# A change to a kernel

A Trainium2 kernel in raw Bass. Each change is traced through the code before it is run; then its result is given, and at the end why.

## The inputs

From the reference program:

~~~python
D_MODEL = 1024
BATCH = 1
SEQ = 512
DEPTH = 2
N_A_LAYERS = DEPTH // 2
N_B_LAYERS = DEPTH - N_A_LAYERS
NORM_EPS = 1e-6
RWKV_HEAD = 64
RWKV_HEADS = D_MODEL // RWKV_HEAD
DECAY_LORA = max(32, int(round(1.8 * (D_MODEL ** 0.5) / 32)) * 32)
AAA_LORA = max(32, int(round(1.8 * (D_MODEL ** 0.5) / 32)) * 32)
GATE_LORA = max(32, int(round(0.6 * (D_MODEL ** 0.8) / 32)) * 32)
GN_EPS = RWKV_HEAD * 1e-5
N_SHIFT_MIX = 6
DIL_PATTERNS = ((128, 1), (512, 4), (2048, 16))
N_DIL_GROUPS = len(DIL_PATTERNS)
DIL_HEADS = 8
DIL_HEAD_DIM = 64
Q_WIDTH = N_DIL_GROUPS * DIL_HEADS * DIL_HEAD_DIM
ATTN_OUT_WIDTH = DIL_HEADS * DIL_HEAD_DIM
N_EXPERT_GROUPS = 4
EXPERTS_PER_GROUP = 4
N_EXPERTS = N_EXPERT_GROUPS * EXPERTS_PER_GROUP
TOP_K_INNER = 2
EXPERT_HIDDEN = D_MODEL // 2
kernel_name = "yoco_rwkv7_dilated_hmoe"
~~~

The reference program's inputs, by name, type and shape:

~~~text
x: float32 [1, 512, 1024]
norm_mix_g: float32 [2, 1024]
norm_ffn_g: float32 [2, 1024]
rwkv_mu: float32 [1, 6, 1024]
rwkv_w_r: float32 [1, 1024, 1024]
rwkv_w_k: float32 [1, 1024, 1024]
rwkv_w_v: float32 [1, 1024, 1024]
rwkv_w0: float32 [1, 1024]
rwkv_w1: float32 [1, 1024, 64]
rwkv_w2: float32 [1, 64, 1024]
rwkv_a0: float32 [1, 1024]
rwkv_a1: float32 [1, 1024, 64]
rwkv_a2: float32 [1, 64, 1024]
rwkv_g1: float32 [1, 1024, 160]
rwkv_g2: float32 [1, 160, 1024]
rwkv_k_k: float32 [1, 1024]
rwkv_k_a: float32 [1, 1024]
rwkv_r_k: float32 [1, 16, 64]
rwkv_ln_w: float32 [1, 1024]
rwkv_ln_b: float32 [1, 1024]
rwkv_w_o: float32 [1, 1024, 1024]
kv_norm_g: float32 [1024]
w_kv: float32 [1024, 3072]
attn_w_q: float32 [1, 1024, 1536]
attn_w_o: float32 [1, 512, 1024]
moe_w_grp: float32 [2, 1024, 4]
moe_b_grp: float32 [2, 4]
moe_w_exp: float32 [2, 1024, 16]
moe_b_exp: float32 [2, 16]
moe_w_gate: float32 [2, 16, 1024, 512]
moe_w_up: float32 [2, 16, 1024, 512]
moe_w_down: float32 [2, 16, 512, 1024]
final_norm_g: float32 [1024]
~~~

## The kernel

This version passes the check below. Parts that the changes do not touch are left out, as marked.

~~~python
import concourse.bass as bass
from concourse import mybir
from contextlib import ExitStack
fp32 = mybir.dt.float32
i32 = mybir.dt.int32
fp32r = mybir.dt.float32r
ALU = mybir.AluOpType
ACT = mybir.ActivationFunctionType
AX = mybir.AxisListType
P = 128
T = 512
D = 1024
J = T // P
KT = D // P
HD = 64
H = D // HD
LORA = 64
GLORA = 160
C = 64
# ... lines 20 to 27 left out
        self.eng, self.sem, self.base, self.n = eng, sem, 0, 0
# ... lines 29 to 32 left out
    def wait(self):
        self.eng.wait_ge(self.sem, self.base + self.n)
# ... lines 35 to 38 left out
        self.before, self.per = self.base + self.n, per
# ... lines 40 to 59 left out
def rwkv_project(nc, io, g, rw):
    with Scope(nc, "project") as s:
# ... lines 62 to 83 left out
        bank = g["bank"]
# ... lines 85 to 100 left out
        def _(sp):
# ... lines 102 to 109 left out
            for at, src in rows:
                sp.dma_start(parrow[at:at + src.shape[0], :], src).then_inc(par_in, 16)
# ... lines 112 to 140 left out
        def _(pe):
# ... lines 142 to 157 left out
            for i, (name, mu) in enumerate(order):
# ... lines 159 to 164 left out
                if name == "g":
                    pe.wait_ge(lora_g, 48)
                    for m, (lo, n) in enumerate([(0, P), (P, GLORA - P)]):
                        b = begin(u)
                        for kt in range(KT):
                            mix(kt)
                            last = nc.tensor.matmul(b[0:n, :], g1[:, kt, lo:lo + n], x[:, kt, :], start=kt == 0, stop=kt == KT - 1)
# ... lines 172 to 306 left out
def rwkv_operands(nc, io, g, rw):
    with Scope(nc, "operands") as s:
# ... lines 309 to 312 left out
        bank = g["bank"]
# ... lines 314 to 317 left out
        def _(dve):
            ch = Chain(dve, order)
            par = g["par"]
            ch.inc(nc.vector.memset(reset[:, :], 1.0))
            ch.wait()
            ch.inc(nc.vector.memset(reset[:, 0:T:C], 0.0))
            nc.vector.tensor_scalar(omk[:, :], par[:, KA_:KA_ + KT], -1.0, 1.0, ALU.mult, ALU.add).then_inc(small, 1)
            for i in range(2):
                nc.vector.tensor_scalar(hsel[:, :, i], par[:, RK_:RK_ + KT], g["blockones"][:, HD * i:HD * i + 1], None, ALU.mult).then_inc(small, 1)
            for m in range(KT):
                nc.vector.tensor_scalar(n[:, m, :], k[:, m, :], par[:, KK_ + m:KK_ + m + 1], None, ALU.mult).then_inc(n_ok, 1)
            ch.wait()
            for m in range(KT):
                nc.vector.tensor_tensor_scan(e1[:, m, :], reset[:, :], w[:, m, :], 0.0, ALU.mult, ALU.add).then_inc(cs_ok, 1)
            for m in range(KT):
                dve.wait_ge(cs_ok, m + 1)
                nc.vector.tensor_tensor(w[:, m, :], e1[:, m, :], w[:, m, :], ALU.subtract).then_inc(ex_ok, 1)
            for m in range(KT):
                dve.wait_ge(root_ok, m + 1)
                ch.link(nc.vector.tensor_scalar(e2[:, m, :], e2[:, m, :], 1e-12, None, ALU.max))
                ch.link(nc.vector.reciprocal(e2[:, m, :], e2[:, m, :]))
                nc.vector.tensor_tensor(n[:, m, :], n[:, m, :], e2[:, m, :], ALU.mult).then_inc(nn_ok, 1)
            dve.wait_ge(sum_ok, KT)
            dve.wait_ge(small, 3)
            for m in range(KT):
                nc.vector.tensor_scalar(tmp[:, m, :], a[:, m, :], par[:, KA_ + m:KA_ + m + 1], omk[:, m:m + 1], ALU.mult, ALU.add).then_inc(rate_ok, 1)
            for m in range(KT):
                dve.wait_ge(rate_ok, m + 1)
                dve.wait_ge(n_ok, m + 1)
                nc.vector.tensor_tensor(k[:, m, :], k[:, m, :], tmp[:, m, :], ALU.mult).then_inc(k_ok, 1)
            for m in range(KT):
                dve.wait_ge(k_ok, m + 1)
                nc.vector.tensor_tensor(tmp[:, m, :], r[:, m, :], k[:, m, :], ALU.mult).then_inc(rk_ok, 1)
            for m in range(KT):
                dve.wait_ge(nn_ok, m + 1)
                last = nc.vector.scalar_tensor_tensor(out=a[:, m, :], in0=n[:, m, :], scalar=-1.0, in1=a[:, m, :], op0=ALU.mult, op1=ALU.mult)
            dve.wait_ge(bonus_mm, 1)
            nc.vector.tensor_copy(g["bonus"][:, :, :], bank[0][:, 0:J * H].rearrange("p (j h) -> p j h", j=J))
            dve.wait_ge(exp_ok, 3)
            for i in range(2):
                nc.vector.tensor_copy(rw["pc"][:, :, KT * i:KT * i + KT].rearrange("p c m -> p m c"), e1[HD * i:HD * i + HD, :, C - 1:T:C])
        @block.scalar
        def _(act):
            for m in range(KT):
                act.wait_ge(n_ok, m + 1)
                nc.scalar.activation(tmp[:, m, :], n[:, m, :], ACT.Square).then_inc(sq_ok, 1)
            for m in range(KT):
                act.wait_ge(sum_ok, m + 1)
                nc.scalar.activation(e2[:, m, :], bank[m][:, :], ACT.Sqrt).then_inc(root_ok, 1)
            act.wait_ge(ex_ok, KT)
            nc.scalar.activation(w[:, :, :], w[:, :, :], ACT.Exp, scale=DECAY).then_inc(exp_ok, 1)
            act.wait_ge(nn_ok, KT)
            nc.scalar.activation(e2[:, :, :], e1[:, :, :], ACT.Exp, scale=-DECAY).then_inc(exp_ok, 1)
            act.wait_ge(exp_ok, 2)
            nc.scalar.activation(e1[:, :, :], e1[:, :, :], ACT.Exp, scale=DECAY).then_inc(exp_ok, 1)
        @block.tensor
        def _(pe):
            for m in range(KT):
                pe.wait_ge(sq_ok, m + 1)
                nc.tensor.matmul(bank[m][:, :], g["blockones"][:, :], tmp[:, m, :], start=True, stop=True).then_inc(sum_ok, 1)
            pe.wait_ge(root_ok, KT)
            pe.wait_ge(small, 3)
            for m in range(KT):
                pe.wait_ge(rk_ok, m + 1)
                for j in range(J):
                    last = nc.tensor.matmul(bank[0][:, H * j + 2 * m:H * j + 2 * m + 2], tmp[:, m, j:T:J], hsel[:, m, :], start=True, stop=True)
            last.then_inc(bonus_mm, 1)
def rwkv_chunks(nc, io, g, rw):
    PAIRS, GP = H // 2, 4
    with Scope(nc, "chunks") as s:
        r, k, w, a, n, e1, e2, tmp = (rw[x] for x in ["r", "k", "w", "a", "n", "e1", "e2", "tmp"])
        tf = tmp[:, :, :].rearrange("p a b -> p (a b)")
        AR, BK, BKS = (tf[:, 1024 * i:1024 * i + 1024].rearrange("p (m x t) -> p m x t", m=KT, x=2) for i in range(3))
        first = s.sb("first", [P, H, 2 * C])
        second = s.sb("second", [P, H, 2 * C])
        nq = s.sb("nq", [P, PAIRS, 2, C])
        nt = s.sb("nt", [P, PAIRS, C])
        be = s.sb("be", [P, PAIRS, 2, C])
        n_diag, t_diag, q_diag = (s.sb(x, [P, PAIRS, 2 * C]) for x in ["n_diag", "t_diag", "q_diag"])
        sv = s.sb("sv", [P, H, HD])
        zv = s.sb("zv", [P, H, HD])
# ... lines 399 to 405 stand in the diff
        heads = lambda b: slice(b, H, 2)
        half = lambda b: slice(C * b, C * b + C)
# ... lines 408 to 417 stand in the diff
        @block.sync
        def _(sp):
            for x in ["v_in", "y_st"]:
                sp.sem_inc(sem[x], 1)
            with sp.Fori(0, NC) as c:
                wait = waiter(sp, c)
                wait("o2_done", 2, 0)
                src = io["v_dram"][bass.ds(c * C, C), :]
                sp.dma_start(sv[C:P, :, :].rearrange("p h v -> p (h v)"), src).then_inc(sem["v_in"], 16)
                sp.dma_start(zv[C:P, :, :].rearrange("p h v -> p (h v)"), src).then_inc(sem["v_in"], 16)
                wait("so_ev", 4, 4)
                sp.dma_start(io["y_dram"][bass.ds(c * C, C), :], ybuf[C:P, :, :].rearrange("p h v -> p (h v)")).then_inc(sem["y_st"], 16)
            sp.wait_ge(sem["y_st"], 16 * NC + 1)
        @block.gpsimd
        def _(pool):
            for x in ["ar_ok", "bk_ok", "bks_ok", "lh_ok", "q_ok", "dec_ok"]:
                pool.sem_inc(sem[x], 1)
            nc.gpsimd.memset(sv[0:C, :, :], 0.0).then_inc(setup, 1)
            pool.wait_ge(setup, 1)
            nc.gpsimd.memset(second[C:P, :, C:2 * C], 0.0).then_inc(setup, 1)
            pool.wait_ge(setup, 2)
            with pool.Fori(0, NC) as c:
                wait = waiter(pool, c)
                wait("t_done", 2, 0)
                wait("n_done", 2, 0)
                pool.sem_inc(turn, 1)
                at = bass.ds(c * C, C)
                nc.gpsimd.tensor_tensor(BK[:, :, 0, :], a[:, :, at], e2[:, :, at], ALU.mult).then_inc(sem["bk_ok"], 1)
                nc.gpsimd.tensor_tensor(BK[:, :, 1, :], k[:, :, at], e2[:, :, at], ALU.mult).then_inc(sem["bk_ok"], 1)
                last_decay = e1[:, :, bass.ds(c * C + (C - 1), 1)].to_broadcast([P, KT, C])
                for i in range(2):
                    wait("bk_ok", 2, i + 1)
                    pool.sem_inc(turn, 1)
                    nc.gpsimd.tensor_tensor(BKS[:, :, i, :], BK[:, :, i, :], last_decay, ALU.mult).then_inc(sem["bks_ok"], 1)
                wait("lh_ok", 2, 0)
                pool.sem_inc(turn, 1)
                nc.gpsimd.tensor_tensor(AR[:, :, 0, :], n[:, :, at], w[:, :, at], ALU.mult).then_inc(sem["ar_ok"], 1)
                nc.gpsimd.tensor_tensor(AR[:, :, 1, :], r[:, :, at], e1[:, :, at], ALU.mult).then_inc(sem["ar_ok"], 1)
                wait("ar_ok", 2, 2)
                wait("o1_done", 2, 0)
                for i in range(2):
                    pool.sem_inc(turn, 1)
                    nc.gpsimd.tensor_copy(first[0:C, 8 * i:8 * i + 8, :], AR[half(i), :, :, :].rearrange("p m x t -> p m (x t)")).then_inc(sem["lh_ok"], 1)
                    wait("lh_ok", 2, i + 1)
                wait("so_ev", 4, 0)
                for i in range(2):
                    pool.sem_inc(turn, 1)
                    nc.gpsimd.tensor_tensor(decayed[:, i::2, :], sv[0:C, i::2, :],
                                            rw["pc"][:, bass.ds(c, 1), KT * i:KT * i + KT].rearrange("p a (m x) -> p (a m) x", x=1).to_broadcast([C, KT, HD]),
                                            ALU.mult).then_inc(sem["dec_ok"], 1)
                    wait("dec_ok", 2, i + 1)
                wait("ne_ok", 2, 2)
                for gr in range(2):
                    nc.gpsimd.tensor_tensor(nq[:, pairs(gr), 1, :], nq[:, pairs(gr), 0, :], spread(g["ident2"][:, :], GP), ALU.add).then_inc(sem["q_ok"], 1)
        @block.scalar
        def _(act):
            for x in ["te_ok", "td_ok", "nd_ok", "nt_ev", "z_ev", "fe_ev_a"]:
                act.sem_inc(sem[x], 1)
            act.wait_ge(zeroed, 3)
            with act.Fori(0, NC) as c:
                wait = waiter(act, c)
                for b in range(2):
                    wait("t_done", 2, b + 1)
                    src = bank[6 + b][:, :].rearrange("p (m r k) -> p m r k", m=GP, r=2)
                    for par in range(2):
# ... lines 483 to 497 stand in the diff
                            nc.scalar.activation(nt[:, pairs(gr), :], src, ACT.Copy).then_inc(sem["nt_ev"], 1)
                for b in range(2):
                    wait("o1_done", 2, b + 1)
                    nc.scalar.activation(zv[0:C, heads(b), :], bank[4 + b][0:C, :].rearrange("p (h v) -> p h v", h=8), ACT.Copy).then_inc(sem["z_ev"], 1)
                for gr in range(2):
                    wait("fe_done", 2, gr + 1)
# ... lines 504 to 510 stand in the diff
                nc.vector.memset(t[:, :, :], 0.0).then_inc(zeroed, 1)
            dve.wait_ge(zeroed, 3)
            with dve.Fori(0, NC) as c:
                wait = waiter(dve, c)
# ... lines 515 to 544 stand in the diff
                    nc.vector.tensor_copy(ybuf[C:P, heads(b), :], bank[4 + b][C:P, :].rearrange("p (h v) -> p h v", h=8)).then_inc(sem["yp_ev"], 1)
                for gr in range(2):
                    wait("fe_done", 2, gr + 1)
                    nc.vector.tensor_copy(second[0:C, GP * gr:GP * gr + GP, :], bank[gr][0:C, :].rearrange("p (h x) -> p h x", h=GP)).then_inc(sem["fe_ev_d"], 1)
                wait("dec_ok", 2, 2)
                wait("yp_ev", 2, 2)
                for b in range(2):
                    wait("o2_done", 2, b + 1)
                    o = bank[4 + b][:, :].rearrange("p (h v) -> p h v", h=8)
                    nc.vector.tensor_tensor(sv[0:C, heads(b), :], o[0:C, :, :], decayed[:, heads(b), :], ALU.add).then_inc(sem["so_ev"], 1)
# ... lines 555 to 561 stand in the diff
            head = lambda place: (2 * place, 0) if place < 8 else (2 * (place - 8) + 1, 1)
            flat = lambda t: t.rearrange("p x t -> p (x t)")
            with pe.Fori(0, NC) as c:
                wait = waiter(pe, c)
                wait("bks_ok", 2, 2)
                wait("te_ok", 8, 0)
                for m in range(KT):
                    ins = nc.tensor.transpose(bank[6 + m // 4][:, 128 * (m % 4):128 * (m % 4) + 128], flat(BKS[:, m, :, :]), g["ident"][:, :])
                    if m % 4 == 3:
                        ins.then_inc(sem["t_done"], 1)
                wait("ar_ok", 2, 2)
                wait("bk_ok", 2, 2)
                wait("fe_ev_d", 2, 0)
                wait("fe_ev_a", 2, 0)
                for q in QUARTERS:
                    for place in range(GP * q, GP * q + GP):
                        h, par = head(place)
                        ins = nc.tensor.matmul(bank[q][:, 128 * (place % 4):128 * (place % 4) + 128],
                                               flat(BK[half(par), h // 2, :, :]), flat(AR[half(par), h // 2, :, :]), start=True, stop=True)
                    ins.then_inc(sem["mm_done"], 1)
                wait("so_ev", 4, 0)
                pe.sem_inc(turn, 1)
                for place in range(H):
                    h, par = head(place)
                    ins = nc.tensor.matmul(bank[4 + place // 8][0:C, C * (place % 8):C * (place % 8) + C],
                                           AR[half(par), h // 2, 0, :], BK[half(par), h // 2, 0, :], start=True, stop=True)
                    if place % 8 == 7:
                        ins.then_inc(sem["n_done"], 1)
# ... lines 590 to 614 stand in the diff
                    ins.then_inc(sem["o1_done"], 1)
                wait("te_ok", 8, 8)
                for gr in range(2):
                    wait("nq_ev", NQ_PER, nq_after(5, gr))
                    for i in range(GP):
                        ins = nc.tensor.matmul(bank[gr][:, 128 * i:128 * i + 128], q_diag[:, GP * gr + i, :], flat(be[:, GP * gr + i, :, :]), start=True, stop=True)
                    ins.then_inc(sem["fe_done"], 1)
                for b in range(2):
                    wait("z_ev", 2, b + 1)
                    wait("yp_ev", 2, b + 1)
                    wait("fe_ev_a" if b else "fe_ev_d", 2, 2)
                    for i in range(8):
                        ins = nc.tensor.matmul(bank[4 + b][:, HD * i:HD * i + HD], second[:, 8 * b + i, :], zv[:, 2 * i + b, :], start=True, stop=True)
                    ins.then_inc(sem["o2_done"], 1)
def rwkv_finish(nc, io, g, rw):
    h = g["h"]
    with Scope(nc, "finish") as s:
        big = lambda x: rw[x][:, :, :].rearrange("p a b -> p (a b)").rearrange("p (j d) -> p j d", j=J)
        y, v, gate, sq, zT = big("r"), big("k"), big("w"), big("a"), rw["n"]
        ring = [rw[x][:, :, :] for x in ["e1", "e2"]]
        lnw, lnb = (rw["tmp"][:, 2 * i:2 * i + 2, :].rearrange("p a b -> p (a b)") for i in range(2))
        mu = s.sb("mu", [P, J, H])
        var = s.sb("var", [P, J, H])
        bank = g["bank"]
        y_in, vg_in, h_in, wo_in, order, mu_ok, cent_ok, sq_ok, var_ok, root_ok = map(
            s.sem, ["y_in", "vg_in", "h_in", "wo_in", "order", "mu_ok", "cent_ok", "sq_ok", "var_ok", "root_ok"])
        rstd_ok, normed, z_ok, tr, ev_a, ev_d, o_done, h_ok, pool_order, ln_in = map(
            s.sem, ["rstd_ok", "normed", "z_ok", "tr", "ev_a", "ev_d", "o_done", "h_ok", "pool_order", "ln_in"])
        wide = lambda t, j: t[:, j, :].rearrange("p (h x) -> p h x", x=1).to_broadcast([P, H, HD])
        split = lambda t, j: t[:, j, :].rearrange("p (h x) -> p h x", h=H)
        block = s.enter_context(nc.Block())
        @block.sync
        def _(sp):
            tiles = lambda d: d.rearrange("(p j) d -> p j d", j=J)
            sp.dma_start(y, tiles(io["y_dram"])).then_inc(y_in, 16)
            sp.dma_start(v, tiles(io["v_dram"])).then_inc(vg_in, 16)
            sp.dma_start(gate, tiles(io["g_dram"])).then_inc(vg_in, 16)
            sp.dma_start(lnw, io["rwkv_ln_w"].to_broadcast([P, D])).then_inc(ln_in, 16)
            sp.dma_start(lnb, io["rwkv_ln_b"].to_broadcast([P, D])).then_inc(ln_in, 16)
            for i in range(2):
                sp.dma_start(ring[i], io["rwkv_w_o"][0, :, 512 * i:512 * i + 512].rearrange("(k p) n -> p k n", p=P)).then_inc(wo_in, 16)
            sp.dma_start(h[:, :, :], tiles(io["x"][0])).then_inc(h_in, 16)
        @block.vector
        def _(dve):
            dve.wait_ge(y_in, 16)
            ch = Chain(dve, order)
            for j in range(J):
                nc.vector.tensor_reduce(out=mu[:, j, :], in_=split(y, j), axis=AX.X, op=ALU.add).then_inc(mu_ok, 1)
            for j in range(J):
                dve.wait_ge(mu_ok, j + 1)
                ch.link(nc.vector.tensor_scalar(mu[:, j, :], mu[:, j, :], 1.0 / HD, None, ALU.mult))
                nc.vector.tensor_tensor(split(y, j), split(y, j), wide(mu, j), ALU.subtract).then_inc(cent_ok, 1)
            dve.wait_ge(vg_in, 32)
            for j in range(J):
                ch.inc(nc.vector.tensor_tensor(split(v, j), split(v, j), wide(g["bonus"], j), ALU.mult))
            for j in range(J):
                dve.wait_ge(sq_ok, j + 1)
                nc.vector.tensor_reduce(out=var[:, j, :], in_=split(sq, j), axis=AX.X, op=ALU.add).then_inc(var_ok, 1)
                dve.wait_ge(root_ok, j + 1)
                nc.vector.reciprocal(var[:, j, :], var[:, j, :]).then_inc(rstd_ok, 1)
            ch.wait()
            for j in range(J):
                dve.wait_ge(normed, j + 1)
                ch.link(nc.vector.tensor_tensor(y[:, j, :], y[:, j, :], v[:, j, :], ALU.add))
                nc.vector.tensor_tensor(y[:, j, :], y[:, j, :], gate[:, j, :], ALU.mult).then_inc(z_ok, 1)
            for kt in range(1, KT, 2):
                dve.wait_ge(tr, kt + 1)
                nc.vector.tensor_copy(zT[:, kt, :], bank[kt][:, :]).then_inc(ev_d, 1)
            dve.wait_ge(h_in, 16)
            for u in range(2 * J):
                dve.wait_ge(o_done, u + 1)
                hh = h[:, u // 2, 512 * (u % 2):512 * (u % 2) + 512]
                nc.vector.tensor_tensor(hh, bank[u][:, :], hh, ALU.add).then_inc(h_ok, 1)
        @block.gpsimd
        def _(pool):
            ch = Chain(pool, pool_order)
            pool.wait_ge(ln_in, 32)
            for j in range(J):
                pool.wait_ge(rstd_ok, j + 1)
                ch.link(nc.gpsimd.tensor_tensor(split(y, j), split(y, j), wide(var, j), ALU.mult))
# ... lines 695 to 721 left out
def moe(nc, io, g, layer):
    h, bank = g["h"], g["bank"]
    NE, NG, EG = 16, 4, 4
# ... lines 725 to 727 left out
    with Scope(nc, f"moe{layer}") as s:
# ... lines 729 to 793 left out
        def product(pe, m, n, slot, b, hi, lo, k0, begin, end):
            pe.wait_ge(m["split_ok"], n + 7)
            wh, wl = (w[slot % SPLITS][:, :].rearrange("p (k n) -> p k n", k=4) for w in (whi, wlo))
            for k in range(4):
                nc.tensor.matmul(bank[b][:, :], hi[:, k0 + k, :], wh[:, k, :], start=begin and k == 0, stop=False)
                nc.tensor.matmul(bank[b][:, :], hi[:, k0 + k, :], wl[:, k, :], start=False, stop=False)
                ins = nc.tensor.matmul(bank[b][:, :], lo[:, k0 + k, :], wh[:, k, :], start=False, stop=end and k == 3)
# ... lines 801 to 880 left out
        def _(sp):
# ... lines 882 to 888 left out
            def load_round(e, x):
                first = isinstance(e, int) and e == 0
                todo = [("gate", 0, e), ("gate", 1, e)] + ([] if first else [("down", 0, e - 1), ("down", 1, e - 1)]) + [("up", 0, e), ("up", 1, e)]
# ... lines 892 to 945 left out
        def _(act):
# ... lines 947 to 964 left out
            def round_(e, x):
                first, last = (isinstance(e, int) and e == v for v in (0, NE - 1))
                todo = ([] if first else [piece(e, x, k) for k in (4, 5)]) + [piece(e + 1, 1 - x, k) for k in range(2 if last else 4)]
                hi = lambda: split_hi(act, main, *todo.pop(0))
                if not first:
                    act_hidden(act, main, e - 1)
                    hi()
                act_gate(act, main, e, piece(e, x, 1)[0])
                hi()
                if not first:
                    act_output(act, main, e - 1, 0, piece(e, x, 2)[0])
                    hi()
# ... lines 977 to 980 left out
                while todo:
                    hi()
# ... lines 983 to 1002 left out
        def _(dve):
# ... lines 1004 to 1023 left out
            gm, psum, m1, m2, top, dd = v4[0], v4[1], v4[2], v4[3], v4[4], v4[5]
            reduce(gm[:, :], gl, ALU.max)
            V.tensor_tensor(v16[0][:, :, :], gl, over(gm), ALU.subtract).then_inc(gs_ok, 1)
            def first_equal(out, vals, m):
                tt(out[:, :, :], vals, over(m), ALU.is_equal)
                tt(out[:, :, :], out[:, :, :], g["down4"][:, :].rearrange("p (x n) -> p x n", x=1).to_broadcast([P, J, 4]), ALU.mult)
                reduce(top[:, :], out[:, :, :], ALU.max)
                tt(out[:, :, :], out[:, :, :], over(top), ALU.is_equal)
# ... lines 1032 to 1077 left out
            def round_(e, x):
                first, last = (isinstance(e, int) and e == v for v in (0, NE - 1))
                todo = ([] if first else [piece(e, x, k) for k in (4, 5)]) + [piece(e + 1, 1 - x, k) for k in range(2 if last else 4)]
                lo = lambda: split_lo(dve, main, *todo.pop(0)[:2])
                if not first:
                    dve_hidden(dve, main, e - 1)
                    lo()
                    lo()
                lo()
                if not last:
                    dve_tokens(dve, main, e + 1, 1 - x)
                while len(todo) > 1:
                    lo()
                dve_up(dve, main, e, piece(e, x, 3 if first else 5)[0])
                lo()
# ... lines 1093 to 1103 left out
            for j in range(J):
                dve.wait_ge(comb_in[j], 32)
                for k in range(2):
                    src = (xn if k == 0 else xnT2)[:, j, :]
                    V.scalar_tensor_tensor(out=h[:, j, :], in0=src, scalar=wgt[:, k, j:j + 1], in1=h[:, j, :], op0=ALU.mult, op1=ALU.add).then_inc(comb_ok, 1)
                    dve.wait_ge(comb_ok, 2 * j + k + 1)
        @block.tensor
        def _(pe):
# ... lines 1112 to 1131 left out
            def round_(e, x):
                first, last = (isinstance(e, int) and e == v for v in (0, NE - 1))
                k = iter(range(6))
                at = lambda: piece(e, x, next(k))[:2]
                pe_gate(pe, main, e, x, 0, *at())
                if not first:
                    pe_hidden(pe, main, e - 1)
                pe_gate(pe, main, e, x, 1, *at())
                if not first:
                    for half in range(2):
                        pe_down(pe, main, e - 1, half, *at())
                if not last:
                    pe_tokens(pe, main, e + 1)
                for half in range(2):
                    pe_up(pe, main, e, x, half, *at())
# ... lines 1147 to 1162 left out
def attention(nc, io, g):
    h, bank = g["h"], g["bank"]
# ... lines 1165 to 1168 left out
    with Scope(nc, "attn") as s:
# ... lines 1170 to 1179 left out
        mask = [s.sb("mask0", [P, J, T]), s.sb("mask1", [P, P]), s.sb("mask2", [P, P])]
# ... lines 1181 to 1188 left out
        pool_order, mask_ok, res_mm, m2_ok, s_done, sm_ok, max_ok, p_ok, t_done, pt_ok, o_done, o_ev = map(
            s.sem, ["pool_order", "mask_ok", "res_mm", "m2_ok", "s_done", "sm_ok", "max_ok", "p_ok", "t_done", "pt_ok", "o_done", "o_ev"])
# ... lines 1191 to 1203 left out
        def _(sp):
            def load(i, src, k, need):
                if need:
                    sp.wait_ge(unit, need)
                sp.dma_start(ring[i][:, :, :] if k == KT else ring[i][:, :, :].rearrange("p a b -> p (a b)").rearrange("p (a b) -> p a b", a=k),
                             src.rearrange("(k p) n -> p k n", p=P)).then_inc(slab_in[i], 16)
            for gi in range(G):
                for i, src in enumerate([io["w_kv"][:, W * gi:W * gi + W], io["attn_w_q"][0, :, W * gi:W * gi + W],
                                         io["w_kv"][:, W * (G + gi):W * (G + gi) + W]]):
                    load(i, src, KT, 12 * (gi - 1) + 4 * (i + 1) if gi else 0)
            load(0, io["attn_w_o"][0], W // P, 12 * (G - 1) + 4)
        @block.gpsimd
        def _(pool):
            ch = Chain(pool, pool_order)
            ch.inc(nc.gpsimd.memset(mask[0][:, :, :], 0.0))
            ch.inc(nc.gpsimd.memset(mask[1][:, :], 0.0))
            ch.inc(nc.gpsimd.memset(mask[2][:, :], 1.0))
# ... lines 1221 to 1223 left out
            m0 = mask[0][:, :, :].rearrange("p j (i k) -> p j i k", i=J)
# ... lines 1225 to 1227 left out
            keep(mask[1][:, :], ALU.is_ge, FAR, 0, [[-1, P]], 1)
            keep(mask[2][:, :], ALU.is_ge, 0.0, 0, [[-1, P]], 1)
# ... lines 1230 to 1233 left out
        def _(act):
# ... lines 1235 to 1245 left out
            def transposed(u):
                act.wait_ge(t_done, u + 1)
# ... lines 1248 to 1250 left out
            for u, (gi, hh, js) in enumerate(units):
                act.wait_ge(max_ok, u + 1)
                if u >= 2:
                    act.wait_ge(t_done, u - 1)
# ... lines 1255 to 1268 left out
        def _(dve):
# ... lines 1270 to 1283 left out
            ch.link(V.tensor_tensor(mask[2][:, :], bank[7][:, 0:P], mask[2][:, :], ALU.mult))
            ch.link(V.tensor_scalar(mask[2][:, :], mask[2][:, :], 1.0, -FAR, ALU.subtract, ALU.mult))
            def output(u):
                gi, hh, js = units[u]
                dve.wait_ge(o_done, u + 1)
                src = bank[5 + u % 2][:, 0:HD * len(js)].rearrange("p (j v) -> p j v", j=len(js))
                V.tensor_copy(oacc[gi][:, js[0]:js[0] + len(js), HD * hh:HD * hh + HD], src).then_inc(o_ev, 1)
            dve.wait_ge(ev_a, NPROJ // 2)
            for u, (gi, hh, js) in enumerate(units):
# ... lines 1293 to 1295 left out
                if gi == 0:
                    V.scalar_tensor_tensor(out=sm[u % 2], in0=bank[u % 3][:, :], scalar=SCALE, in1=mask[0][:, js[0], :], op0=ALU.mult, op1=ALU.add).then_inc(sm_ok, 1)
                    dve.wait_ge(sm_ok, u + 1)
                    V.tensor_reduce(out=negm[:, gi, js[0], hh:hh + 1], in_=sm[u % 2], axis=AX.X, op=ALU.max, negate=True).then_inc(max_ok, 1)
                else:
                    v3 = lambda x: x.rearrange("p (j t) -> p j t", j=J)
                    V.scalar_tensor_tensor(out=v3(sm[u % 2]), in0=v3(bank[u % 3][:, :]), scalar=SCALE,
                                           in1=mask[gi][:, :].rearrange("p (x t) -> p x t", x=1).to_broadcast([P, J, P]), op0=ALU.mult, op1=ALU.add).then_inc(sm_ok, 1)
# ... lines 1304 to 1344 left out
        def _(pe):
# ... lines 1346 to 1391 left out
            for u in range(NU):
# ... lines 1393 to 1399 left out
                ins.then_inc(t_done, 1)
# ... lines 1401 to 1447 left out
def build(nc, io, out):
    top = Scope(nc, "all")
    with top:
        g = {
            "ident": top.sb("ident", [P, P]), "par": top.sb("par", [P, P]), "eps": top.sb("eps", [P, 2]),
            "blockones": top.sb("blockones", [P, P]), "chmask": top.sb("chmask", [P, P]), "upper": top.sb("upper", [P, P]), "ones": top.sb("ones", [P, P]), "h": top.sb("h", [P, J, D]),
            "ident2": top.sb("ident2", [P, C]), "down4": top.sb("down4", [P, 4]), "base16": top.sb("base16", [P, 16]), "tokid": top.sb("tokid", [P, J]), "ints": top.sb("ints", [P, 16], i32), "lowmask": top.sb("lowmask", [C, C]), "bonus": top.sb("bonus", [P, J, H]),
            "bank": [top.ps(f"bank{i}", [P, 512]) for i in range(8)],
            "ready": top.sem("constants_ready"),
# ... lines 1457 to 1463 left out
        io["v_dram"] = nc.dram_tensor("v_dram", [T, D], fp32).ap()
# ... lines 1465 to 1535 left out
~~~

## The check

Each version is built for the chip and then run in the instruction-level simulator with its race detector on. The run must end, and the outputs must be finite and agree with the reference within bounds. A version can fail by a data race, a semaphore race, a deadlock, NaN or inf, wrong values, a read of memory that it has not written, or a refusal by the build. The simulator fills memory that was never written with NaN and refuses most reads of bytes that still belong to an earlier tile. The race detector takes semaphore waits and drains, with what follows from them, as order. Queue order serves between TensorE's matmuls and transposes, except in the row-tile case below; on another engine it does not order a compute instruction's write after an earlier compute instruction's read, whatever the distance. It also counts as data races, when nothing orders them, two engines on one PSUM bank and 32-partition quadrant, reads included; two matmuls from different row tiles of one tiling mode into one bank and quadrant; and two Pool instructions in which different Q7 cores both read or both write the same 16 partitions, the cores being counted from each operand's start partition. A wait on an engine's compute instruction covers its earlier compute instructions. Most reads of SBUF or PSUM bytes last written under another tensor's name are refused, padding included.

## Change 1, to the kernel above

~~~diff
--- before.py
+++ after.py
@@ -399,7 +399,7 @@
         decayed = s.sb("decayed", [C, H, HD])
         ybuf = s.sb("ybuf", [P, H, HD])
         bank = g["bank"]
-        names = ["ar_ok", "bk_ok", "bks_ok", "lh_ok", "mm_done", "n_done", "t_done", "me_ok", "ne_ok", "te_ok", "q_ok", "lv_done", "td_ok", "nd_ok",
+        names = ["ar_ok", "bk_ok", "bks_ok", "lh_ok", "mm_done", "n_done", "t_done", "tm_ok", "me_ok", "ne_ok", "te_ok", "q_ok", "nq_done", "nt_done", "td_ok", "nd_ok",
                  "nq_ev", "nt_ev", "o1_done", "z_ev", "yp_ev", "fe_done", "fe_ev_d", "fe_ev_a", "o2_done", "so_ev", "dec_ok", "v_in", "y_st"]
         sem = {x: s.sem(x) for x in names}
         setup, zeroed, turn = s.sem("setup"), s.sem("zeroed"), s.sem("turn")
@@ -408,10 +408,11 @@
         pairs = lambda gr: slice(GP * gr, GP * gr + GP)
         spread = lambda t, m: t.rearrange("p (x t) -> p x t", x=1).to_broadcast([t.shape[0], m, t.shape[1]])
         QUARTERS = [0, 2, 1, 3]
-        NW, TW = [3, 4, 4, 3, 1, 2], [3, 3, 3, 3, 2]
+        NW, TW = [3, 4, 4, 4, 1, 2], [3, 3, 3, 3, 2]
         NQ_PER, NT_PER = 2 * sum(NW), 2 * sum(TW)
         nq_after = lambda lv, gr: 2 * sum(NW[:lv]) + (gr + 1) * NW[lv]
         nt_after = lambda lv, gr: 2 * sum(TW[:lv]) + (gr + 1) * TW[lv]
+        nq_later, nt_later = [2, 2, 2, 2, 0, 0], [1, 1, 1, 1, 0]
         block = s.enter_context(nc.Block())
         def waiter(eng, c):
             return lambda name, per, k: eng.wait_ge(sem[name], c * per + (k + 1))
@@ -483,15 +484,15 @@
                         nc.scalar.activation(be[half(par), pairs(b), 0, :], src[0:C, :, par, :], ACT.Copy).then_inc(sem["te_ok"], 1)
                         nc.scalar.activation(second[C:P, 8 * par + GP * b:8 * par + GP * b + GP, 0:C], src[C:P, :, par, :], ACT.Copy).then_inc(sem["te_ok"], 1)
                 for i, q in enumerate(QUARTERS):
-                    wait("me_ok", 12, 3 * i + 1)
+                    wait("tm_ok", 4, i + 1)
                     nc.scalar.activation(t_diag[half(q // 2), pairs(q % 2), half(q // 2)], nt[half(q // 2), pairs(q % 2), :], ACT.Copy).then_inc(sem["td_ok"], 1)
                 for b in range(2):
                     wait("ne_ok", 2, b + 1)
                     nc.scalar.activation(n_diag[half(b), :, half(b)], nq[half(b), :, 0, :], ACT.Copy).then_inc(sem["nd_ok"], 1)
                 for lv in range(5):
                     for gr in range(2):
-                        wait("lv_done", 12, 2 * lv + gr + 1)
-                        src = bank[2 + gr][:, 0:GP * C].rearrange("p (h t) -> p h t", h=GP)
+                        wait("nt_done", 10, 2 * lv + gr + 1)
+                        src = bank[4 + gr][:, 0:GP * C].rearrange("p (h t) -> p h t", h=GP)
                         for b in range(2):
                             nc.scalar.activation(t_diag[half(b), pairs(gr), half(b)], src[half(b), :, :], ACT.Copy).then_inc(sem["nt_ev"], 1)
                         if lv < 4:
@@ -504,7 +505,7 @@
                     nc.scalar.activation(second[0:C, 8 + GP * gr:8 + GP * gr + GP, :], bank[gr][C:P, :].rearrange("p (h x) -> p h x", h=GP), ACT.Copy).then_inc(sem["fe_ev_a"], 1)
         @block.vector
         def _(dve):
-            for x in ["me_ok", "ne_ok", "nq_ev", "yp_ev", "fe_ev_d", "so_ev"]:
+            for x in ["tm_ok", "me_ok", "ne_ok", "nq_ev", "yp_ev", "fe_ev_d", "so_ev"]:
                 dve.sem_inc(sem[x], 1)
             mask = g["chmask"]
             for t in (n_diag, t_diag, q_diag):
@@ -515,30 +516,36 @@
                 for i, q in enumerate(QUARTERS):
                     wait("mm_done", 4, i + 1)
                     b = bank[q][:, :].rearrange("p (h x) -> p h x", h=GP)
-                    top, at = half(q // 2), pairs(q % 2)
-                    nc.vector.tensor_tensor(nt[top, at, :], b[0:C, :, 0:C], spread(mask[0:C, 0:C], GP), ALU.mult).then_inc(sem["me_ok"], 1)
-                    nc.vector.tensor_tensor(be[top, at, 1, :], b[0:C, :, C:2 * C], spread(mask[0:C, C:2 * C], GP), ALU.mult).then_inc(sem["me_ok"], 1)
-                    nc.vector.tensor_tensor(first[C:P, GP * q:GP * q + GP, :], b[C:P, :, :], spread(mask[C:P, :], GP), ALU.mult).then_inc(sem["me_ok"], 1)
+                    nc.vector.tensor_tensor(nt[half(q // 2), pairs(q % 2), :], b[0:C, :, 0:C], spread(mask[0:C, 0:C], GP), ALU.mult).then_inc(sem["tm_ok"], 1)
                 for b in range(2):
                     wait("n_done", 2, b + 1)
                     nc.vector.tensor_tensor(nq[half(b), :, 0, :], bank[4 + b][0:C, :].rearrange("p (h t) -> p h t", h=8),
                                             spread(g["lowmask"][:, :], 8), ALU.mult).then_inc(sem["ne_ok"], 1)
                 for lv in range(6):
                     for gr in range(2):
-                        wait("lv_done", 12, 2 * lv + gr + 1)
-                        b = bank[gr][:, :].rearrange("p (h x t) -> p h x t", h=GP, x=2)
+                        wait("nq_done", 12, 2 * lv + gr + 1)
+                        b = bank[6 + gr][:, :].rearrange("p (h x t) -> p h x t", h=GP, x=2)
                         at = pairs(gr)
                         if lv == 0:
                             wait("q_ok", 2, gr + 1)
+                            wait("nd_ok", 2, 2)
                         if 0 < lv < 5:
                             nc.vector.tensor_tensor(nq[:, at, 1, :], b[:, :, 1, :], nq[:, at, 1, :], ALU.add).then_inc(sem["nq_ev"], 1)
-                        if lv < 3:
+                        if lv < 4:
                             nc.vector.tensor_copy(nq[:, at, 0, :], b[:, :, 0, :]).then_inc(sem["nq_ev"], 1)
+                        if lv < 4:
+                            wait("nt_done", 10, 2 * lv + gr + 1)
+                            wait("nq_ev", NQ_PER, nq_after(lv, gr) - nq_later[lv])
                         for x in range(2):
                             if lv < 4:
-                                nc.vector.tensor_copy(n_diag[half(x), at, half(x)], b[half(x), :, 0, :]).then_inc(sem["nq_ev"], 1)
+                                nc.vector.tensor_copy(n_diag[half(x), at, half(x)], nq[half(x), at, 0, :]).then_inc(sem["nq_ev"], 1)
                             if lv == 5:
                                 nc.vector.tensor_tensor(q_diag[half(x), at, half(x)], b[half(x), :, 1, :], nq[half(x), at, 1, :], ALU.add).then_inc(sem["nq_ev"], 1)
+                    if lv < 4:
+                        q = QUARTERS[lv]
+                        b = bank[q][:, :].rearrange("p (h x) -> p h x", h=GP)
+                        nc.vector.tensor_tensor(be[half(q // 2), pairs(q % 2), 1, :], b[0:C, :, C:2 * C], spread(mask[0:C, C:2 * C], GP), ALU.mult).then_inc(sem["me_ok"], 1)
+                        nc.vector.tensor_tensor(first[C:P, GP * q:GP * q + GP, :], b[C:P, :, :], spread(mask[C:P, :], GP), ALU.mult).then_inc(sem["me_ok"], 1)
                 wait("y_st", 16, 0)
                 for b in range(2):
                     wait("o1_done", 2, b + 1)
@@ -555,7 +562,7 @@
                     nc.vector.tensor_tensor(ybuf[C:P, heads(b), :], o[C:P, :, :], ybuf[C:P, heads(b), :], ALU.add).then_inc(sem["so_ev"], 1)
         @block.tensor
         def _(pe):
-            for x in ["mm_done", "n_done", "t_done", "lv_done", "o1_done", "fe_done", "o2_done"]:
+            for x in ["mm_done", "n_done", "t_done", "nq_done", "nt_done", "o1_done", "fe_done", "o2_done"]:
                 pe.sem_inc(sem[x], 1)
             pe.wait_ge(setup, 2)
             pe.wait_ge(zeroed, 3)
@@ -590,25 +597,31 @@
                 for lv in range(6):
                     for gr in range(2):
                         if lv == 0:
-                            wait("me_ok", 12, 6 * (gr + 1))
                             wait("ne_ok", 2, 2)
+                            wait("te_ok", 8, 4 * (gr + 1))
                             wait("td_ok", 4, 2 * (gr + 1))
-                            wait("nd_ok", 2, 2)
                         else:
-                            wait("nq_ev", NQ_PER, nq_after(lv - 1, gr))
-                            wait("nt_ev", NT_PER, nt_after(lv - 1, gr))
+                            wait("nq_ev", NQ_PER, nq_after(lv - 1, gr) - nq_later[lv - 1])
+                            wait("nt_ev", NT_PER, nt_after(lv - 1, gr) - nt_later[lv - 1])
                         if lv == 1:
                             wait("q_ok", 2, gr + 1)
                         lo, hi = (0, 1) if lv == 0 else (0, 2) if lv < 4 else (1, 2)
                         for i in range(GP):
-                            ins = nc.tensor.matmul(bank[gr][:, 2 * C * i + C * lo:2 * C * i + C * hi], t_diag[:, GP * gr + i, :],
+                            ins = nc.tensor.matmul(bank[6 + gr][:, 2 * C * i + C * lo:2 * C * i + C * hi], t_diag[:, GP * gr + i, :],
                                                    flat(nq[:, GP * gr + i, lo:hi, :]), start=True, stop=True)
+                        ins.then_inc(sem["nq_done"], 1)
                         if lv < 5:
+                            if lv == 0:
+                                wait("nd_ok", 2, 2)
+                            else:
+                                wait("nq_ev", NQ_PER, nq_after(lv - 1, gr))
+                                wait("nt_ev", NT_PER, nt_after(lv - 1, gr))
                             for i in range(GP):
-                                ins = nc.tensor.matmul(bank[2 + gr][:, C * i:C * i + C], n_diag[:, GP * gr + i, :], nt[:, GP * gr + i, :], start=True, stop=True)
-                        ins.then_inc(sem["lv_done"], 1)
+                                ins = nc.tensor.matmul(bank[4 + gr][:, C * i:C * i + C], n_diag[:, GP * gr + i, :], nt[:, GP * gr + i, :], start=True, stop=True)
+                            ins.then_inc(sem["nt_done"], 1)
                 wait("lh_ok", 2, 2)
                 wait("v_in", 32, 32)
+                wait("me_ok", 8, 8)
                 for b in range(2):
                     for i in range(8):
                         ins = nc.tensor.matmul(bank[4 + b][:, HD * i:HD * i + HD], first[:, 8 * b + i, :], sv[:, 2 * i + b, :], start=True, stop=True)
~~~

### Trace

1. Diff in order.
   - Names: `lv_done` becomes `nq_done` and `nt_done`; `tm_ok` is new.
   - `NW[3]` goes 3 to 4; `nq_later` and `nt_later` are added.
   - ACT: `t_diag` waits `tm_ok`; the level copies wait `nt_done` and read `bank[4 + gr]`.
   - DVE: the quarter loop keeps only `nt`. Level reads move to `bank[6 + gr]`, and `n_diag` is copied from `nq` in SBUF. The `be` and `first` masking moves to the end of levels 0 to 3.
   - PE: products go to banks 6/7 (nq) and 4/5 (nt) with split waits; `me_ok` 8 is awaited before o1.

2. Counts.
   - nq_ev per group: lv0 is copy plus two n_diag, 3. lv1 to lv3 are add, copy, two n_diag, 4. lv4 is 1 and lv5 is 2. That matches `NW`; NQ_PER = 36.
   - nt_ev: two `t_diag` plus `nt` for lv<4 is 3, and lv4 is 2. That matches `TW`; NT_PER = 28.
   - me_ok: four quarters times two is 8, as in `wait("me_ok", 8, 8)`.
   - tm_ok is 4, nq_done 12, nt_done 10 (lv<5).
   - The three new names get an initial `sem_inc` from their incrementing engine, agreeing with the `k + 1` in `waiter`. No printed wait on `lv_done`, or on `me_ok` with 12, remains.

3. Early thresholds.
   - `nq_after(0,0) - 2` = 1, the lv0 copy. `nq_after(1,0) - 2` = 6+4-2 = 8: count 7 is the add, 8 the copy. `nq_after(3,1) - 2` = 22+8-2 = 28: lv3 gr1 starts at 26, so 27 is the add and 28 the copy.
   - `nt_after - 1` comes after both `t_diag` writes and before `nt`, which ACT issues third.
   - For lv4 both offsets are 0, matching `NW[4]` = 1 and `TW[4]` = 2.

4. Banks 6/7. Can the lv0 product hit ACT's transpose reads?
   - ACT posts four te_ok per b, and bank `6 + b` is read in pass b. `wait("te_ok", 8, 4 * (gr + 1))` covers bank 6 for gr 0 and bank 7 for gr 1.
   - Later levels: DVE reads the bank only in the add and the copy, both at or before the early threshold. The n_diag copies no longer read PSUM, so the early overwrite is covered.
   - lv5 is read for q_diag, and PE waits `nq_after(5, gr)` before fe, hence before the next trip's transposes.
   - lv0 writes only the x=0 columns and DVE reads only x=0. lv1 to lv3 write both. lv4 and lv5 write and read x=1.

5. Banks 4/5. The n matmuls write them, DVE reads them for ne_ok, and PE waits `ne_ok` 2 before any level. At lv>0 the nt product waits the full `nt_after(lv-1, gr)`, which includes ACT's `nt` read. ACT's lv4 reads are awaited by the lv5 entry, with offset 0, for both groups, before o1 writes those banks. No cross-row-tile overlap arises: the 64-row n matmuls into bank 5 are complete by ne_ok.

6. Banks 0 to 3 are now held until masking is done. The fe product rewrites banks 0/1 after o1, which follows `me_ok` 8. The next trip's mm follows the same wait in the PE stream. Nothing else writes these banks during the levels, so the delayed reads see mm data, and DVE had waited all four mm_done.

7. SBUF ACT/PE hazards.
   - `t_diag`: ACT overwrites it after nt_done. The nq product precedes that nt product in TensorE's in-order stream, so its read is finished.
   - `nt`: ACT overwrites it after the nt product. Its first values from DVE reach PE through tm_ok, ACT's td copy and `td_ok` 2*(gr+1); quarter order 0,2,1,3 gives both halves of pairs(0) after two.
   - ACT's own `nt` read in td, before the lv0 `nt` write, is ordered through td_ok, PE and nt_done.

8. `nq` and `n_diag` at lv0. The product no longer waits nd_ok, so can DVE overwrite `nq` under ACT's n_diag copy? DVE has its own `wait("nd_ok", 2, 2)`, and `wait("q_ok", 2, gr + 1)` for Pool's read. Its n_diag write waits `nt_done`, and that product waited nd_ok.

9. RAW within DVE: the n_diag copy reads `nq[..., 0, :]` just written by the preceding copy. The wait on `nq_after(lv, gr) - 2` is satisfied only by that copy's increment, so the read is ordered.

10. WAR within DVE: the lv n_diag read against the lv+1 write of `nq[..., 0, :]`. PE's nq_done(lv+1) follows only the early threshold, so it does not cover the n_diag read; does anything else?
    - gr 0: DVE's lv gr1 wait at `nq_after(lv,1) - 2` lies above `nq_after(lv,0)`. At lv0 that is 4 against 3. It covers gr 0's n_diag reads.
    - gr 1, lv0: the reads end at count 6. The lv1 gr0 wait is for 8, and it precedes the lv1 gr1 copy. The same holds at lv1 to lv2 and lv2 to lv3.
    - lv3: the next write is ne in the next trip. PE's lv4 nt products waited the full `nq_after(3, gr)`, and n_done comes later in PE order.
    So the self-wait does double duty.

11. The other DVE chain: the add at lv+1 reads `nq[..., 1, :]` written at lv. The early threshold includes the add, so nq_done carries the order. lv5 follows `nq_after(4, gr)`. At lv1, Pool's value comes under q_ok, awaited by both DVE and PE.

12. n_diag as PE operand: the lv+1 nt product waits the full `nq_after(lv, gr)`. The overwrite at lv+1 waits nt_done(lv+1). No overlap remains.

13. Moved `be` and `first` writes. Last trip's fe and o1 reads precede this trip's mm in PE order, and DVE waited mm_done. o1 reads `first` after me_ok 8; fe reads `be` later still. `be[..., 0, :]` is covered by te_ok 8. Operands keep their old shapes and partitions, one PSUM input each.

14. Cycles at lv0.
    - PE's gr0 nq needs ne_ok, te_ok 4 and td_ok 2, all produced before any level wait. nd_ok comes from ACT before its nt_done wait, and q_ok from Pool after ne_ok.
    - DVE copies and waits nt_done(1), which needs only nd_ok.
    - PE then does gr1 (te 8, td 4), and lv1 gr0 with nq_ev 1 and nt_ev 2.
    - Mid trip, lv2 gr0: nq needs `nq_after(1,0) - 2`, before DVE's n_diag writes. Those need nt_done(lv1, gr0), already issued by PE.
    - lv4: DVE waits only nq_done. lv5: no nt. The masking waits for nothing new, so no ring closes.

15. Semaphores: every new count has one incrementing engine, and waits have fixed thresholds per trip. Across trips c*36, c*28, c*12, c*10, c*8 and c*4 match the increments. Scope's allocation lines are left out; the net growth is two semaphores and no buffers.

16. Weighing: arithmetic is unchanged and each moved wait has a replacement. The riskiest access is the n_diag read of `nq` in SBUF while PE runs ahead; it closes with `wait("nq_ev", NQ_PER, nq_after(lv, gr) - nq_later[lv])` on DVE. The forecast is that the version passes, with residual risk in some ordering overlooked.

Verdict before the run: it passes the check (chance of passing: 88 in 100).

### Result

The version passed the check.

## Why change 1 passed

A near version failed with a data race:

~~~text
PsumBankConflict: PSUM bank conflict (core 0): PE WRITE(all_bank6) and the earlier DVE READ(all_bank6) both use PSUM bank 6, partitions 0-31, and nothing orders them: the earlier instruction is DVE instruction #176 and engine PE is only synchronized with DVE instructions through #175.
Prior Instruction I-1400 : DVE TensorCopy wait:S[chunks_nt_done]>=R[DVE_tmp_1397] out=[dt.float32@chunks_n_diag_set:[[1024, 64], [128, 4], [1, 64]]] in=[dt.float32@all_bank6_set:[[512, 64], [128, 4], [1, 64]]]  update:S[chunks_nq_ev]++1
[cut]
~~~

From that version to this one:

~~~diff
--- before.py
+++ after.py
@@ -409,5 +409,5 @@
         spread = lambda t, m: t.rearrange("p (x t) -> p x t", x=1).to_broadcast([t.shape[0], m, t.shape[1]])
         QUARTERS = [0, 2, 1, 3]
-        NW, TW = [3, 4, 4, 3, 1, 2], [3, 3, 3, 3, 2]
+        NW, TW = [3, 4, 4, 4, 1, 2], [3, 3, 3, 3, 2]
         NQ_PER, NT_PER = 2 * sum(NW), 2 * sum(TW)
         nq_after = lambda lv, gr: 2 * sum(NW[:lv]) + (gr + 1) * NW[lv]
@@ -532,11 +532,12 @@
                         if 0 < lv < 5:
                             nc.vector.tensor_tensor(nq[:, at, 1, :], b[:, :, 1, :], nq[:, at, 1, :], ALU.add).then_inc(sem["nq_ev"], 1)
-                        if lv < 3:
+                        if lv < 4:
                             nc.vector.tensor_copy(nq[:, at, 0, :], b[:, :, 0, :]).then_inc(sem["nq_ev"], 1)
                         if lv < 4:
                             wait("nt_done", 10, 2 * lv + gr + 1)
+                            wait("nq_ev", NQ_PER, nq_after(lv, gr) - nq_later[lv])
                         for x in range(2):
                             if lv < 4:
-                                nc.vector.tensor_copy(n_diag[half(x), at, half(x)], b[half(x), :, 0, :]).then_inc(sem["nq_ev"], 1)
+                                nc.vector.tensor_copy(n_diag[half(x), at, half(x)], nq[half(x), at, 0, :]).then_inc(sem["nq_ev"], 1)
                             if lv == 5:
                                 nc.vector.tensor_tensor(q_diag[half(x), at, half(x)], b[half(x), :, 1, :], nq[half(x), at, 1, :], ALU.add).then_inc(sem["nq_ev"], 1)
~~~

The place most likely to break is bank `6 + gr`. PE re-enters it for the next level once `nq_after(lv - 1, gr) - nq_later[lv - 1]` is met, a count that leaves out the two `n_diag` copies.

In the near version those copies read `b[half(x), :, 0, :]`, the PSUM bank itself. The message names such a copy, I-1400, waiting on `chunks_nt_done`, as DVE #176 reading bank 6; PE is ordered only through #175, likely the add or copy just before it. The PE write is likely the next level's `t_diag` product.

This version reads `nq[half(x), at, 0, :]` from SBUF, so the last PSUM read is the `nq` copy, which the early count includes. Level 3 now needs that copy too: hence `lv < 4` and `NW[3]` = 4, which puts count 28 on the copy for group 1. The added `wait("nq_ev", NQ_PER, nq_after(lv, gr) - nq_later[lv])` orders the copy's write before the `n_diag` reads.

The rule, from the message and the Trainium skill's PSUM page: two engines on one bank and quadrant need an order between them, whatever the columns. The skill page reports the collision as a hardware error on trn2; this pair on a chip is not run.

The trace in hindsight. Step 4 decided it: "The n_diag copies no longer read PSUM" is the difference the near run turned on. Steps 9 and 10 close the hazards the rerouting brings, the read after the copy and the next level's overwrite; recounted, thresholds 1, 4, 8 and 28 hold, as do 36 and 28 per trip. Step 15 rested in part on the left-out Scope lines; the pass settles that the two extra semaphores fit, at the build, and in the simulator that no ring from step 14 closes.

To carry over. When a TensorE wait is lowered to let it rewrite a PSUM bank early, list every other engine's read or write of that bank and check that each falls at or before the lowered count or is covered by another wait. If a read is rerouted through SBUF, check also that the same-engine write is awaited and the semaphore totals recounted.
